# A change to a kernel

A Trainium2 kernel in raw Bass. Each change is traced through the code before it is run; then its result is given, and at the end why.

## The inputs

From the reference program:

~~~python
D_MODEL = 1024
BATCH = 1
SEQ = 128
DEPTH = 2
DEC_BATCH = 1
DEC_SEQ = 512
PAST_LEN = 128
GRID_W = 64
POOL_WINDOWS = (2, 4, 8, 16)
POOL_GROUPS = 4
POOL_GC = 128
POOL_WIDTH = POOL_GROUPS * POOL_GC
NA_HEADS = 8
NA_HEAD_DIM = 64
NA_WIDTH = NA_HEADS * NA_HEAD_DIM
NA_WIN_ROWS = 8
NA_WIN_COLS = 16
MLA_HEADS = 8
MLA_NOPE_DIM = 64
MLA_ROPE_DIM = 32
MLA_V_DIM = 64
MLA_QK_DIM = MLA_NOPE_DIM + MLA_ROPE_DIM
MLA_Q_LORA = 384
MLA_KV_LORA = 256
MLA_WIDTH = MLA_HEADS * MLA_V_DIM
N_BRANCHES = 3
BRANCH_WIDTH = 512
IN_SPLIT_SIZES = (POOL_WIDTH, NA_WIDTH, NA_WIDTH, NA_WIDTH, MLA_Q_LORA, MLA_KV_LORA, MLA_ROPE_DIM, N_BRANCHES * D_MODEL)
IN_COLS = POOL_WIDTH + 3 * NA_WIDTH + MLA_Q_LORA + MLA_KV_LORA + MLA_ROPE_DIM + N_BRANCHES * D_MODEL
N_GROUPS = 4
EXPERTS_PER_GROUP = 4
N_EXPERTS = N_GROUPS * EXPERTS_PER_GROUP
TOP_K = 2
EXPERT_FF = 256
ROPE_BASE = 10000.0
EPS = 1e-6
Q_BLOCK = 128
NEG_INF = -1e30
kernel_name = 'hybrid_diffusion_prefix_step'
~~~

The reference program's inputs, by name, type and shape:

~~~text
x_prompt: float32 [1, 128, 1024]
x_sample: float32 [1, 512, 1024]
cache_na_k: float32 [1, 2, 128, 8, 64]
cache_na_v: float32 [1, 2, 128, 8, 64]
cache_mla_ckv: float32 [1, 2, 128, 256]
cache_mla_kpe: float32 [1, 2, 128, 32]
c: float32 [1, 1024]
c_ctx: float32 [1024]
w_mod: float32 [2, 1024, 6144]
b_mod: float32 [2, 6144]
g_pre_mix: float32 [2, 1024]
g_post_mix: float32 [2, 1024]
g_pre_ffn: float32 [2, 1024]
g_post_ffn: float32 [2, 1024]
w_in: float32 [2, 1024, 5792]
w_pool: float32 [2, 4, 128, 128]
pool_scale: float32 [2, 512]
na_rpb: float32 [2, 8, 15, 31]
mla_q_norm: float32 [2, 384]
mla_w_uq: float32 [2, 384, 768]
mla_kv_norm: float32 [2, 256]
mla_w_ukv: float32 [2, 256, 1024]
w_branch: float32 [2, 3, 512, 1024]
w_out: float32 [2, 1024, 1024]
w_group_router: float32 [2, 1024, 4]
w_expert_router: float32 [2, 1024, 16]
w_exp_gate: float32 [2, 16, 1024, 256]
w_exp_up: float32 [2, 16, 1024, 256]
w_exp_down: float32 [2, 16, 256, 1024]
~~~

## The kernel

This version passes the check below. Parts that the changes do not touch are left out, as marked.

~~~python
import concourse.bass as bass
from concourse import mybir
from contextlib import ExitStack
F32 = mybir.dt.float32
F32R = mybir.dt.float32r
U32 = mybir.dt.uint32
ALU = mybir.AluOpType
ACT = mybir.ActivationFunctionType
AX_X = mybir.AxisListType.X
ds = bass.ds
P = 128
D = 1024
KD = D // P
N_CTX, N_LAT = 128, 512
T = N_CTX + N_LAT
TT = T // P
N_CACHE = 128
KEYS = T + N_CACHE
KT = KEYS // P
DEPTH = 2
# ... lines 21 to 23 left out
NH, HD = 8, 64
NM = NH * HD // P
RD = 32
QKD = HD + RD
QL, KVL = 384, 256
QT, KVT = QL // P, KVL // P
LOW = QL + KVL + RD
MOD = 6 * D
NMOD = MOD // 512
EPS = 1e-6
NG, EG = 4, 4
NE = NG * EG
FF = 256
FT = FF // P
DR = 14
POOL_W = (2, 4, 8, 16)
PADT = 8 + N_CTX + 16 + N_LAT + 8
C_AT, L_AT = 8, 8 + N_CTX + 16
BLOCK = P
NB = (2 * T + NE * (BLOCK - 1)) // BLOCK
NB += NB % 2
# ... lines 45 to 48 left out
NSLOT = 3
SLOT = 4096
# ... lines 51 to 54 left out
CONST_COLS = [("ident", P), ("tri", P), ("ones", P), ("mask", GW), ("rope", N_LAT), ("cos", 4 * RD), ("sin", 4 * RD),
              ("rev", TT * EG), ("tok", TT), ("blk", NB), ("first", NB + 1), ("behind", P),
              ("edge", 4 * 16)]
MODS = [(j, 0) for j in range(4, NMOD)] + [(j, 1) for j in range(4)]
N_NA, N_ML, N_IN = 2, 4, 6
# ... lines 60 to 63 left out
def mod_before(n):
    return n - 1 if n < N_IN else n - 2 if n >= N_IN + 2 else None
def plan_jobs():
    jobs = [("xt", t) for t in range(TT)]
# ... lines 68 to 97 left out
def plan_chunks():
# ... lines 99 to 102 left out
    chunks += mods(0, N_NA) + [(("ukv",), ("kn", NH - 1)), (("uq",), ("qm", NH - 1))] + mods(N_NA, N_IN)
# ... lines 104 to 106 left out
    chunks += [(("out", 0), ("y", TT - 1)), (("out", 1), ("y", TT - 1))] + mods(N_IN, NMOD)
    return chunks
def bass_hybrid_step(nc, x0, k_cache_t, v_cache, ckv_cache_t, kpe_cache_t, c_t, mod_aux, w_mod, w_in, w_pool,
                     pool_scale, rpb_rows, q_norm, kv_norm, w_uq, w_ukv, w_branch, w_out, w_router,
                     w_gate, w_up, w_down, consts, zeros,
                     x_res, o_nk_t, o_nv, o_ckv_t, o_kpe):
# ... lines 113 to 117 left out
    with ExitStack() as ctx:
        sems = []
        def sem(name):
            s = ctx.enter_context(nc.semaphore(name))
            sems.append(s)
            return s
        def sb(name, shape, dt=F32):
            return ctx.enter_context(nc.sbuf_tensor(name, shape, dt))
        def twins(name, n):
            with nc.sbuf_tensor(name + "_r", [P, n], F32R) as as_r:
                pass
            return sb(name, [P, n]), as_r
        ring = sb("ring", [P, NSLOT * SLOT])
        hT = sb("hT", [P, KD * T])
        ysT, ysT_r = twins("ysT", 2 * NM * T)
        NQ_W, T_W, NK_W, NV_W = NM * T, NH * DR * GW, NM * KEYS, KT * 512
        R1_W = NQ_W + T_W + NK_W + NV_W
        r1, r1_r = twins("r1", R1_W)
        PART = KD * 256
        mid, mid_r = twins("mid", 4 * PART)
        LOW_W = QT * T + KVT * KEYS
        assert LOW_W + KEYS + 2 * LOW + 4 * T <= 4 * PART
        u_sb = sb("u_sb", [P, NM * PADT])
# ... lines 141 to 146 left out
        def view(buf, at, n, **kw):
            v = buf[:, at:at + n]
            if kw:
                (name, size), = kw.items()
                v = v.rearrange(f"p ({name} z) -> p {name} z", **{name: size})
            return v
        low_t = view(mid, 0, LOW_W)
        kpeT = view(mid, LOW_W, KEYS)
        low_tm = view(mid, LOW_W + KEYS, 2 * LOW)
        pp = view(mid, LOW_W + KEYS + 2 * LOW, 4 * T)
        w_high = [view(mid_r, 2 * i * PART, PART, k=KD) for i in range(2)]
# ... lines 158 to 167 stand in the diff
        tb = view(r1, NQ_W, T_W, h=NH)
        nkT = view(r1, NQ_W + T_W, NK_W, m=NM)
        nv = view(r1, NQ_W + T_W + NK_W, NV_W, t=KT)
        qT = view(r1, 0, NH * T, h=NH)
        kT = view(r1, NH * T, NH * KEYS, h=NH)
        vm = view(r1, NH * T + NH * KEYS, KT * 512, t=KT)
        assert NH * T + NH * KEYS + KT * 512 <= R1_W
# ... lines 175 to 177 left out
        probs = [view(pp, 0, T), view(pp, T, T), view(low_tm, 0, T)]
        probT = [view(pp, 2 * T, T), view(pp, 3 * T, T)]
        c_probs, c_probT = view(pp, 0, NH * P, h=NH), view(pp, 2 * T, NH * P, h=NH)
        yT = [None, view(ysT, 0, NM * T, m=NM), view(ysT, NM * T, NM * T, m=NM)]
        u_pad = view(u_sb, 0, NM * PADT, m=NM)
        sum_a = view(ysT, NM * T, PADT)
        sum_b = view(ysT, NM * T + PADT, PADT)
        mergedT = view(hT, 0, KD * T, k=KD)
        yT[0] = view(r1, 2 * KD * T, NM * T, m=NM)
        sig = view(r1, (2 * KD + NM) * T, 2 * T, a=2)
        prod = view(r1, (2 * KD + NM + 2) * T, 2 * T, a=2)
        x2 = view(r1, KD * T, TT * D, t=TT)
        gb1 = view(u_sb, 0, 2 * D, a=2)
        bc2 = view(r1, 0, 4 * D, a=4)
        yb = view(pp, 0, 2 * D, a=2)
        h2 = view(ysT, 0, TT * D, t=TT)
        h2T = view(low_t, 0, 2 * D, a=2)
        squares = view(r1, 4 * D, D)
        tail = (2 * KD + NM + 4) * T
        st_ml = view(r1, NH * T + NH * KEYS + KT * 512, 512)
        assert NH * T + NH * KEYS + KT * 512 + 512 + 1024 <= R1_W and tail + 512 <= R1_W
        aux_na, aux_ml = view(ysT, NM * T + 2 * PADT, 1024), view(r1, R1_W - 1024, 1024)
        st_in = view(low_tm, T, 512)
        aux = [aux_na] * N_NA + [aux_ml] * (N_IN - N_NA) + [view(low_tm, 0, 1024), view(low_t, 2 * D, 1024)] * 3
# ... lines 202 to 216 stand in the diff
        where = {}
        for name, n in CONST_COLS:
            where[name] = (at, at + n)
# ... lines 220 to 227 left out
        sm_at = [0]
        def sm(n):
            a = sm_at[0]
# ... lines 231 to 237 stand in the diff
        c_max, c_sum, c_inv = sm(NH), sm(NH), sm(NH)
        negms = [negm] + [sm(1) for _ in range(2)]
        rsums = [rsum[:, i:i + 1] for i in range(3)]
        cvraw = sm(2 * KD)
        LG = NG + NE
        lg = sm(TT * LG).rearrange("p (t n) -> p t n", t=TT)
        def smt(n):
            return sm(TT * n).rearrange("p (t n) -> p t n", t=TT)
# ... lines 246 to 249 left out
        both = sm(2 * TT).rearrange("p (i n) -> p i n", n=1)
        slot1, slot2 = both[:, 0:TT, :], both[:, TT:2 * TT, :]
        place = sm(2 * TT).rearrange("p (i n) -> p i n", n=1)
        reached = view(pp, 512, 2 * TT * (NB + 1), i=2 * TT)
        in_block = view(pp, 1024, 2 * TT * NB, i=2 * TT)
        at_place = view(low_t, 0, 2 * TT * P, i=2 * TT)
        elm, big = smt(4), smt(1)
        rot = sm(RD)
        swapped = view(low_tm, T, N_LAT)
        n_e, blocks, blk_end, blk_start = sm(NE), sm(NE), sm(NE), sm(NE)
        bexp, npair_f, halves = sm(NB), sm(1), sm(NB // 2)
        bcmp = view(pp, 0, NB * NE, a=NB)
        slot_ids = ids[:, 0:2 * TT]
        blk_ids = ids[:, 16:16 + NB]
        pair_count = ids[:, 16 + NB:17 + NB]
        src_id = [ids[:, 60:61], ids[:, 61:62]]
        src_ids = sb("src_ids", [P, NB], U32)[:, :]
        pair = [ctx.enter_context(nc.psum_tensor(f"pair{i}", [P, 1024], F32)) for i in range(NPAIR)]
        opair = ctx.enter_context(nc.psum_tensor("opair", [P, 1024], F32))
        MID = 512 - T // 2
# ... lines 270 to 296 stand in the diff
        caches_out, kpe_out = sem("caches_out"), sem("kpe_out")
        q_ready = sem("q_ready")
        c_shifted, c_exped, c_scaled = sem("c_shifted"), sem("c_exped"), sem("c_scaled")
        biased, exped, scaled, pv_done, o_freed = (sem(n) for n in ("biased", "exped", "scaled", "pv_done", "o_freed"))
        merged, x2_in, gb_in, bc2_in = sem("merged"), sem("x2_in"), sem("gb_in"), sem("bc2_in")
        x2_new, h2_ready, h2_stored = sem("x2_new"), sem("h2_ready"), sem("h2_stored")
        routed_a, routed_b, chosen, slots_ready, marks_ready, blocks_ready = (
            sem(n) for n in ("routed_a", "routed_b", "chosen", "slots_ready", "marks_ready", "blocks_ready"))
        id_ready, ran_on = sem("id_ready"), sem("ran_on")
        xg_in = [sem(f"xg_in{i}") for i in range(2)]
        picked = [sem(f"picked{i}") for i in range(TT)]
        up_in = [sem(f"up_in{i}") for i in range(2)]
        down_in = [sem(f"down_in{i}") for i in range(2)]
        t_filled, t_freed, h_filled, sil_ready, hid_ready, y_filled, y_read = (
            sem(n) for n in ("t_filled", "t_freed", "h_filled", "sil_ready", "hid_ready", "y_filled", "y_read"))
# ... lines 312 to 318 stand in the diff
                eng.wait_ge(freed[PAIR_OF[key]], USE_OF[key] - 1)
            return pair[PAIR_OF[key]]
        def await_job(eng, key):
# ... lines 322 to 325 left out
        def half_source(eng, i):
            key, a, _ = HALVES[i]
            eng.wait_ge(landed[SLOT_OF[key]], 16 * FILL_OF[key])
            return view(ring, SLOT_OF[key] * SLOT, SLOT, k=KD)[:, :, a * 256:(a + 1) * 256]
        def await_mod_stored(eng, n):
            eng.wait_ge(mod_stored[n % 2], 16 * (n // 2 + 1))
        block = ctx.enter_context(nc.Block())
        @block.sync
        def _(sp):
            sp.dma_start(cst[:, :], consts).then_inc(consts_in, 16)
            sp.dma_start(cvraw, c_t).then_inc(cv_in, 16)
# ... lines 337 to 343 stand in the diff
                for g in range(2):
                    for i, c0 in enumerate((D, 0)):
                        sp.dma_start(bc1[g][:, i, :], mod_rows[g:g + 1, c0:c0 + D].partition_broadcast(P)).then_inc(signal, 16)
            sp.wait_ge(pro_stored, 16)
            load_rows(pro_bc_in)
            with sp.Fori(0, DEPTH) as L:
                def src(key):
                    kind = key[0]
                    wl = w_in[ds(L, 1)].rearrange("a (k p) n -> p (a k) n", p=P)
                    if kind == "mod":
                        j, ahead = MODS[key[1]]
                        w = w_mod[ds((L + ahead) % DEPTH, 1)].rearrange("a (k p) n -> p (a k) n", p=P)
# ... lines 356 to 362 left out
                    if kind == "ukv":
                        return w_ukv[ds(L, 1)].rearrange("a (k p) n -> p (a k) n", p=P)
                    if kind == "uq":
                        return w_uq[ds(L, 1)].rearrange("a (k p) n -> p (a k) n", p=P)
                    if kind == "gate":
                        c0 = G_AT + key[2] * D + key[1] * 512
                        return wl[:, :, c0:c0 + 512]
                    if kind == "branch":
                        w = w_branch[ds(L, 1)].rearrange("a n (k p) d -> p (a n k) d", p=P)
# ... lines 372 to 377 stand in the diff
                        n = stored[0]
                        j = MODS[n][0]
# ... lines 380 to 386 stand in the diff
                        if last_reader is None:
                            sp.wait_ge(parts_ready, HALF_OF[(before, 1)] + 1)
# ... lines 389 to 391 left out
                            store_mods(before[1])
                    s = src(key)
# ... lines 394 to 399 stand in the diff
                        if mod_before(n) is not None:
                            store_mods(mod_before(n))
# ... lines 402 to 405 left out
                        if n == N_IN:
                            store_mods(n - 1)
                            await_mod_stored(sp, n - 1)
                            await_job(sp, ("gate", KD - 1, 2))
                        sp.dma_start(aux[n][0:2], mod_aux[ds((L + ahead) % DEPTH, 1)][:, j:j + 1].rearrange("a b r n -> (a b r) n"))\
                            .then_inc(aux_in[n % 2], 16)
                sp.wait_ge(blocks_ready, 1)
                n_pairs = sp.value_load(pair_count[0:1], min_val=1, max_val=NB // 2)
                await_job(sp, ("mod", NMOD - 2))
                with sp.Fori(0, n_pairs) as it:
                    for s in range(2):
                        if s:
                            await_job(sp, ("mod", NMOD - 1))
                        e = sp.value_load(blk_ids[0:1, ds(it * 2 + s, 1)], min_val=0, max_val=NE - 1)
                        sp.wait_ge(h_filled, it * 2 + (s + 1))
                        for w, at_ in ((w_gate, 0), (w_up, 2048)):
                            sp.dma_start(w13[s][:, at_:at_ + 2048].rearrange("p (k f) -> p k f", k=KD),
                                         w[ds(L * NE + e, 1)].rearrange("a (k p) f -> p (a k) f", p=P)).then_inc(up_in[s], 16)
                        sp.wait_ge(y_filled, it * 2 + (s + 1))
                        sp.dma_start(w2s[s].rearrange("p (k f) -> p k f", k=FT),
                                     w_down[ds(L * NE + e, 1)].rearrange("a (k p) f -> p (a k) f", p=P)).then_inc(down_in[s], 16)
# ... lines 427 to 432 stand in the diff
                        sp.wait_ge(added, t + 1)
# ... lines 434 to 451 stand in the diff
                steps = [0]
                def chain(ins):
# ... lines 454 to 461 stand in the diff
                act.dma_start(view(wpool_sb, 0, NM * P, g=NM), layer(w_pool).rearrange("a g c d -> c (a g) d")).then_inc(small_in, 16)
                act.dma_start(view(router_sb, 0, KD * LG, k=KD), layer(w_router).rearrange("a (k p) n -> p (a k) n", p=P)).then_inc(small_in, 16)
                def split_high(i):
                    if i >= 2:
# ... lines 466 to 477 stand in the diff
                act.dma_start(nkT[:, :, T:KEYS], layer(k_cache_t).rearrange("a (m p) t -> p (a m) t", p=P)).then_inc(caches_in, 16)
                act.dma_start(nv[:, KT - 1, :], layer(v_cache).rearrange("a p n -> p (a n)")).then_inc(caches_in, 16)
                for t in range(TT):
                    ps = await_job(act, ("xt", t))
                    nc.scalar.copy(h_high[:, t, :], ps[:, :]).then_inc(h_high_ready, 1)
                    nc.scalar.copy(h_t[:, :, t * P:(t + 1) * P], ps[:, :].rearrange("p (k c) -> p k c", k=KD))\
                        .then_inc(freed[PAIR_OF[("xt", t)]], 1)
# ... lines 485 to 505 left out
                act.dma_start(kpeT[HD:QKD, T:KEYS], layer(kpe_cache_t).rearrange("a p t -> p (a t)")).then_inc(caches_in, 16)
                tr = layer(rpb_rows).rearrange("a q h r c -> q (a h) r c")
# ... lines 508 to 520 stand in the diff
                                         accum_out=ss2[:, 2 * t:2 * t + 1])
                    nc.scalar.activation(pp[:, QL:QL + KVL], ps[:, LMID + QL:LMID + QL + KVL], ACT.Square,
                                         accum_out=ss2[:, 2 * t + 1:2 * t + 2]).then_inc(low_sq, 1)
# ... lines 524 to 536 left out
                def attention(kind, base):
# ... lines 538 to 542 left out
                    for i in range(len(units) + LAG_PV):
# ... lines 544 to 551 left out
                        if i < len(units):
                            act.wait_ge(biased, base + i + 1)
                            if kind == "na":
                                nc.scalar.activation(probs[i % 3], probs[i % 3], ACT.Exp,
                                                     bias=negms[i % 3], accum_out=rsums[i % 3]).then_inc(exped, 1)
                            else:
# ... lines 558 to 560 left out
                                nc.scalar.activation(probs[i % 3], ps[:, MID:MID + T], ACT.Exp,
                                                     bias=negms[i % 3], scale=scale, accum_out=rsums[i % 3])\
# ... lines 563 to 580 left out
                await_mod_stored(act, 1)
                for g in range(2):
                    act.dma_start(gb1[:, g, :], mod_rows[g:g + 1, 2 * D:3 * D].partition_broadcast(P)).then_inc(gb_in, 16)
                for i, (m, n) in enumerate(MERGE):
                    ps = await_job(act, ("gate", m, n))
                    if i >= 2:
                        await_read(act, ("branch", *MERGE[i - 2]))
                    nc.scalar.activation(sig[:, i % 2, :], ps[:, MID:MID + T], ACT.Sigmoid)\
                        .then_inc(freed[PAIR_OF[("gate", m, n)]], 1)
# ... lines 590 to 595 stand in the diff
                for g in range(2):
                    act.dma_start(bc2[:, 2 * g, :], mod_rows[g:g + 1, 4 * D:5 * D].partition_broadcast(P)).then_inc(bc2_in, 16)
                    act.dma_start(bc2[:, 2 * g + 1, :], mod_rows[g:g + 1, 3 * D:4 * D].partition_broadcast(P)).then_inc(bc2_in, 16)
# ... lines 599 to 605 left out
                def root(t, count):
                    act.wait_ge(ms3, count)
                    nc.scalar.activation(rs[:, t:t + 1], rs[:, t:t + 1], ACT.Sqrt).then_inc(root3, 1)
                for t in range(TT):
                    ps = await_job(act, ("y", t))
                    if t >= 2:
                        act.wait_ge(x2_new, t - 1)
                    nc.scalar.activation(yb[:, t % 2, :], ps[:, :], ACT.Square, accum_out=ss[:, t:t + 1]).then_inc(sq3, 1)
                    root(t, 2 * t + 1)
                    act.wait_ge(x2_new, t + 1)
                    if t >= 1:
                        act.wait_ge(sq3, 2 * t)
                    nc.scalar.activation(squares, x2[:, t, :], ACT.Square,
                                         accum_out=ss[:, t:t + 1]).then_inc(sq3, 1)
                    root(t, 2 * t + 2)
# ... lines 621 to 637 stand in the diff
                    for s in range(2):
                        act.wait_ge(h_filled, it * 2 + (s + 3))
                        nc.scalar.activation(sil[:, s, :], pair[1][:, s * 512:s * 512 + FF], ACT.Silu).then_inc(sil_ready, 1)
                        act.wait_ge(y_filled, it * 2 + (s + 3))
                        act.wait_ge(yo_stored[s], it * 16 + 16)
# ... lines 643 to 650 stand in the diff
                first_gated(0)
                for t in range(TT):
# ... lines 653 to 662 stand in the diff
        @block.vector
        def _(dve):
            V = nc.vector
            dve.wait_ge(consts_in, 16)
            dve.wait_ge(pro_aux_in, 16)
            for i in range(4):
                dve.wait_ge(pro_filled, i + 1)
                V.scalar_tensor_tensor(out=pro_st[0:2, i, :], in0=pair[i // 2][0:2, (i % 2) * 512:(i % 2 + 1) * 512],
                                       scalar=float(i // 2), in1=pro_aux[0:2, i, 0:512],
# ... lines 672 to 677 stand in the diff
                def link(ins):
                    ins.then_inc(dve_step, 1)
                    steps[0] += 1
                    dve.wait_ge(dve_step, steps[0])
                def mod_rows_of(n):
                    ps = await_job(dve, ("mod", n))
                    dve.wait_ge(aux_in[n % 2], 16 * (n // 2 + 1))
                    if mod_before(n) is not None:
                        await_mod_stored(dve, mod_before(n))
                    one = 1.0 if MODS[n][0] // 2 in (1, 4) else 0.0
                    V.scalar_tensor_tensor(out=modst[n][0:2], in0=ps[0:2, 0:512], scalar=one, in1=aux[n][0:2, 0:512],
                                           op0=ALU.add, op1=ALU.add).then_inc(freed[PAIR_OF[("mod", n)]], 1)
                    await_read(dve, ("mod", n))
                    V.tensor_tensor(modst[n][0:2], modst[n][0:2], aux[n][0:2, 512:1024], ALU.mult).then_inc(mod_row, 1)
                def split_low(i):
# ... lines 693 to 710 stand in the diff
                    V.tensor_tensor(h_low[:, t, :].rearrange("p (k c) -> p k c", k=KD), h_t[:, :, t * P:(t + 1) * P],
                                    h_high[:, t, :].rearrange("p (k c) -> p k c", k=KD), ALU.subtract)\
                        .then_inc(h_parts_ready, 1)
# ... lines 714 to 739 left out
                for t in range(TT):
                    dve.wait_ge(low_sq, t + 1)
                    V.tensor_scalar(rs2[:, 2 * t:2 * t + 1], ss2[:, 2 * t:2 * t + 1], 1.0 / QL, EPS, ALU.mult, ALU.add)
                    V.tensor_scalar(rs2[:, 2 * t + 1:2 * t + 2], ss2[:, 2 * t + 1:2 * t + 2], 1.0 / KVL, EPS,
                                    ALU.mult, ALU.add).then_inc(low_ms, 1)
# ... lines 745 to 751 left out
                    if t:
# ... lines 753 to 759 left out
                        last = V.tensor_tensor(kp, kp, rot, ALU.add)
# ... lines 761 to 765 left out
                def attention(kind, base, n_mod):
                    n = 1 if kind == "na" else 2
                    def maxima(i):
                        h, t = units[i]
                        ps = await_job(dve, (kind + "s", i))
                        if kind == "na":
# ... lines 772 to 774 left out
                            V.tensor_tensor_reduce(probs[i % 3][:, 0:N_LAT], ps[:, MID:MID + N_LAT],
                                                   tb[:, h, r0 * GW:r0 * GW + N_LAT], 1.0, LEAST,
                                                   ALU.add, ALU.max, mxs[i % 2][:, 0:1])
                            V.tensor_scalar(probs[i % 3][:, N_LAT:T], ps[:, MID + N_LAT:MID + T], 1.0, LEAST,
                                            ALU.mult, ALU.max, accum_out=mxs[i % 2][:, 1:2])\
# ... lines 780 to 801 left out
                    dve.sem_inc(c_shifted, 1)
                    dve.wait_ge(c_exped, n)
                    link(V.tensor_reduce(c_sum, c_probs, AX_X, ALU.add))
# ... lines 805 to 829 left out
                for h in range(NH):
# ... lines 831 to 838 left out
                    V.tensor_tensor(qT[HD:QKD, h, N_CTX:T], qT[HD:QKD, h, N_CTX:T], swapped[HD:QKD], ALU.add)\
# ... lines 840 to 847 left out
                await_mod_stored(dve, N_IN - 1)
                split_low(N_WIN + 1)
                dve.wait_ge(g_parts_ready, KD)
                for i, (m, n) in enumerate(MERGE):
# ... lines 852 to 856 left out
                    if n:
                        await_read(dve, ("branch", m, n))
                        ins = V.tensor_tensor(mergedT[:, m, :], mergedT[:, m, :], prod[:, i % 2, :], ALU.add)
# ... lines 860 to 863 left out
                def inverse_root(t, count):
                    dve.wait_ge(sq3, count)
                    V.tensor_scalar(rs[:, t:t + 1], ss[:, t:t + 1], 1.0 / D, EPS, ALU.mult, ALU.add).then_inc(ms3, 1)
                    dve.wait_ge(root3, count)
                    link(V.reciprocal(rstd[:, t:t + 1], rs[:, t:t + 1]))
# ... lines 869 to 871 left out
                dve.wait_ge(gb_in, 32)
                dve.wait_ge(x2_in, 16)
                for t in range(TT):
                    g = min(t, 1)
                    inverse_root(t, 2 * t + 1)
                    V.scalar_tensor_tensor(out=yb[:, t % 2, :], in0=pair[PAIR_OF[("y", t)]][:, :], scalar=rstd[:, t:t + 1],
# ... lines 878 to 880 left out
                    V.tensor_tensor(x2[:, t, :], x2[:, t, :], yb[:, t % 2, :], ALU.add).then_inc(x2_new, 1)
# ... lines 882 to 884 left out
                    link(V.scalar_tensor_tensor(out=h2[:, t, :], in0=x2[:, t, :], scalar=rstd[:, t:t + 1],
                                                in1=bc2[:, 2 * g, :], op0=ALU.mult, op1=ALU.mult))
                    V.tensor_tensor(h2[:, t, :], h2[:, t, :], bc2[:, 2 * g + 1, :], ALU.add).then_inc(h2_ready, 1)
                    if t >= 2:
                        logits(t - 2)
                mod_rows_of(N_IN)
                logits(TT - 2)
                mod_rows_of(N_IN + 1)
# ... lines 893 to 910 left out
                link(V.tensor_reduce(el, ch1.rearrange("p t (g e) -> p t e g", g=NG), AX_X, ALU.add))
                link(V.reduce_max(m1, el, AX_X))
                first_max(el, oh1, m1)
                link(V.scalar_tensor_tensor(out=elm, in0=oh1, scalar=NEG, in1=el, op0=ALU.mult, op1=ALU.add))
# ... lines 915 to 921 left out
                V.tensor_tensor(chs, ch1, ch2, ALU.add).then_inc(chosen, 1)
                mod_rows_of(N_IN + 2)
                dve.wait_ge(routed_b, 2)
                V.tensor_reduce(gsum, e4, AX_X, ALU.add)
                link(V.tensor_scalar(m1, m2, 1.0, None, ALU.add))
# ... lines 927 to 934 left out
                for t in range(1, TT):
                    link(V.tensor_tensor(slots[:, t, :], pos[:, t, :], n_e, ALU.add))
                    link(V.tensor_tensor(n_e, tot[:, t, :], n_e, ALU.add))
                dve.sem_inc(freed[PAIR_OF[("cnt", 0)]], 1)
                link(V.tensor_scalar(blocks, n_e, 0.0, None, ALU.is_gt))
                for j in range(1, TT):
                    link(V.scalar_tensor_tensor(out=blocks, in0=n_e, scalar=float(j * BLOCK), in1=blocks,
                                                op0=ALU.is_gt, op1=ALU.add))
                link(V.tensor_tensor_scan(blk_end, ones[:, 0:NE], blocks, 0.0, ALU.mult, ALU.add))
                link(V.tensor_tensor(blk_start, blk_end, blocks, ALU.subtract))
                for t in range(TT):
                    last = V.scalar_tensor_tensor(out=slots[:, t, :], in0=blk_start, scalar=float(BLOCK),
                                                  in1=slots[:, t, :], op0=ALU.mult, op1=ALU.add)
# ... lines 948 to 950 left out
                V.tensor_reduce(slot1, ch1, AX_X, ALU.add)
                link(V.tensor_reduce(slot2, ch2, AX_X, ALU.add))
                n2 = [P, 2 * TT, NB + 1]
                link(V.tensor_tensor(reached, both.to_broadcast(n2), const("first").unsqueeze(1).to_broadcast(n2), ALU.is_ge))
                link(V.tensor_reduce(place, reached, AX_X, ALU.add))
                link(V.scalar_tensor_tensor(out=place, in0=place, scalar=-float(BLOCK), in1=both, op0=ALU.mult, op1=ALU.add))
                V.tensor_tensor(at_place, place.to_broadcast([P, 2 * TT, P]),
                                const("behind").unsqueeze(1).to_broadcast([P, 2 * TT, P]), ALU.is_equal)
                link(V.tensor_tensor(in_block, reached[:, :, 0:NB], reached[:, :, 1:NB + 1], ALU.subtract))
                for k in range(2):
                    half = in_block[:, k * TT:(k + 1) * TT, :]
                    ins = V.tensor_tensor(half, half, const("tok").unsqueeze(2).to_broadcast([P, TT, NB]), ALU.mult)
                ins.then_inc(marks_ready, 1)
                V.tensor_copy(slot_ids.unsqueeze(2), both).then_inc(slots_ready, 1)
                link(V.tensor_tensor(bcmp, blk_end.unsqueeze(1).to_broadcast([P, NB, NE]),
                                     const("blk").unsqueeze(2).to_broadcast([P, NB, NE]), ALU.is_le))
                link(V.tensor_reduce(bexp, bcmp, AX_X, ALU.add))
                link(V.tensor_scalar(bexp, bexp, float(NE - 1), None, ALU.min))
                V.tensor_copy(blk_ids, bexp)
                link(V.tensor_scalar(halves, const("blk")[:, 0:NB:2], blk_end[:, NE - 1:NE], None, ALU.is_lt))
                link(V.tensor_reduce(npair_f, halves, AX_X, ALU.add))
                V.tensor_copy(pair_count, npair_f).then_inc(blocks_ready, 1)
                mod_rows_of(N_IN + 3)
                mod_rows_of(N_IN + 4)
                ps = await_job(dve, ("list", 0))
                V.tensor_copy(src_ids, ps[:, 0:NB]).then_inc(freed[PAIR_OF[("list", 0)]], 1)
                dve.sem_inc(t_filled, 2)
                dve.sem_inc(h_filled, 2)
                dve.sem_inc(y_filled, 2)
                mod_rows_of(N_IN + 5)
                dve.sem_inc(t_freed, 1)
                dve.sem_inc(hid_ready, 3)
# ... lines 983 to 985 left out
                def hidden(b, s):
                    dve.wait_ge(sil_ready, b + 2)
                    V.tensor_tensor(hid[:, s, :], sil[:, s, :], pair[1][:, s * 512 + FF:s * 512 + 2 * FF], ALU.mult)\
                        .then_inc(hid_ready, 1)
                dve.wait_ge(blocks_ready, 1)
                n_pairs = dve.value_load(pair_count[0:1], min_val=2, max_val=NB // 2)
                transposed(0, 0)
                with dve.Fori(0, n_pairs - 1) as it:
# ... lines 994 to 1000 left out
                dve.wait_ge(gb_in, 64)
                def mix(t):
                    a, b = picks[t][:, 0, :], picks[t][:, 1, :]
                    dve.wait_ge(gated, t + 1)
                    dve.wait_ge(picked[t], 32)
                    V.scalar_tensor_tensor(out=a, in0=b, scalar=gate2[:, t, :], in1=a, op0=ALU.mult, op1=ALU.add)\
                        .then_inc(mixed, 1)
                mix(0)
                for t in range(TT):
                    a = picks[t][:, 0, :]
# ... lines 1011 to 1013 left out
                    V.scalar_tensor_tensor(out=a, in0=a, scalar=rstd[:, t:t + 1], in1=gb2[:, min(t, 1), :],
                                           op0=ALU.mult, op1=ALU.mult).then_inc(normed, 1)
                dve.wait_ge(normed, TT)
                V.tensor_tensor(x2[:, TT - 1, :], x2[:, TT - 1, :], a, ALU.add).then_inc(x2_new, 1)
                dve.wait_ge(x2_new, TT + 1)
                dve.sem_inc(layer_done, 1)
# ... lines 1020 to 1022 left out
        def _(pool):
            G = nc.gpsimd
            pool.wait_ge(consts_in, 16)
            with pool.Fori(0, DEPTH) as L:
                steps = [0]
                def link(ins):
                    ins.then_inc(pool_step, 1)
# ... lines 1030 to 1035 stand in the diff
                                    h_high[:, t, :].rearrange("p (k c) -> p k c", k=KD), ALU.subtract)\
                        .then_inc(h_parts_ready, 1)
                pool.wait_ge(bias_in, 32)
                tbr = r1[:, NQ_W:NQ_W + T_W].rearrange("p (r c) -> p r c", c=GW)
                G.tensor_tensor(tbr, tbr, const("mask").unsqueeze(1).to_broadcast([P, NH * DR, GW]), ALU.add)\
# ... lines 1041 to 1043 left out
                for g, w in enumerate(POOL_W):
                    u = u_pad[:, g, :]
                    link(G.tensor_tensor(sum_a[:, 1:PADT], u[:, 0:PADT - 1], u[:, 1:PADT], ALU.add))
                    cur, nxt, lo, hi = sum_a, sum_b, 1, PADT
                    for d in (1, 2, 4)[:g]:
                        link(G.tensor_tensor(nxt[:, lo + d:hi - d], cur[:, lo:hi - 2 * d], cur[:, lo + 2 * d:hi], ALU.add))
# ... lines 1050 to 1069 left out
                n_pairs = pool.value_load(pair_count[0:1], min_val=1, max_val=NB // 2)
                with pool.Fori(0, n_pairs) as it:
                    for s in range(2):
                        pool.wait_ge(t_filled, it * 2 + (s + 1))
                        pool.sem_inc(ran_on, 1)
                        G.tensor_copy(src_id[s], src_ids[:, ds(it * 2 + s, 1)]).then_inc(id_ready, 1)
                        pool.wait_ge(id_ready, it * 2 + (s + 1))
                        pool.sem_inc(ran_on, 1)
# ... lines 1078 to 1081 left out
                pool.sem_inc(ran_on, 1)
                for t in range(TT):
                    for k in range(2):
                        i = k * TT + t
                        pool.indirect_dma_start(picks[t][:, k, :], None, expert_out,
                                                bass.IndirectOffsetOnAxis(ap=slot_ids[:, i:i + 1], axis=0))\
                            .then_inc(picked[t], 16)
                for t in range(TT):
                    pool.wait_ge(picked[t], 32)
                for t in range(TT - 1):
                    pool.wait_ge(normed, t + 1)
                    G.tensor_tensor(x2[:, t, :], x2[:, t, :], picks[t][:, 0, :], ALU.add).then_inc(added, 1)
                pool.wait_ge(added, TT - 1)
                pool.dma_reset()
                pool.sem_inc(layer_done, 1)
# ... lines 1097 to 1099 left out
        def _(pe):
            pe.wait_ge(cv_ready, 1)
            pe.wait_ge(consts_in, 16)
            for i in range(4):
                pe.wait_ge(pro_in[i], 16)
                for k in range(KD):
                    last = nc.tensor.matmul(pair[i // 2][0:2, (i % 2) * 512:(i % 2 + 1) * 512], cvec[:, k, :],
                                            pro_w[i][:, k, :], start=k == 0, stop=k == KD - 1)
                last.then_inc(pro_filled, 1)
            pe.wait_ge(pro_rows, 4)
            with pe.Fori(0, DEPTH) as L:
                def chunk(key, k, n):
                    pe.wait_ge(landed[SLOT_OF[key]], 16 * FILL_OF[key])
                    return view(ring, SLOT_OF[key] * SLOT, k * n, k=k)
# ... lines 1114 to 1156 left out
                for t in range(TT):
                    pe.wait_ge(h_ready, t + 1)
                    turned(("xt", t), [(hb[:, t % 2, k * P:(k + 1) * P], k * P) for k in range(KD)])
# ... lines 1160 to 1174 left out
                await_read(pe, ("xt", TT - 1))
# ... lines 1176 to 1253 left out
                w = chunk(("uq",), QT, 1024)
# ... lines 1255 to 1300 left out
                def list_tokens(_):
                    pe.wait_ge(marks_ready, 1)
                    ps = pair_for(pe, ("list", 0))
                    for i in range(2 * TT):
                        last = mm(ps[:, 0:NB], at_place[:, i, :], in_block[:, i, :], i == 0, i == 2 * TT - 1)
# ... lines 1306 to 1309 left out
                for n in range(NMOD - 3, NMOD):
# ... lines 1311 to 1314 left out
                n_pairs = pe.value_load(pair_count[0:1], min_val=2, max_val=NB // 2)
# ... lines 1316 to 1343 left out
                with pe.Fori(0, n_pairs - 1) as it:
# ... lines 1345 to 1357 left out
                pe.sem_inc(layer_done, 1)
                pe.wait_ge(go["pe"], 1)
                pe.sem_clear(go["pe"])
def kernel(**inputs):
# ... lines 1362 to 1368 left out
    ar["x0"] = np.concatenate([a["x_prompt"][0], a["x_sample"][0]])
    ar["k_cache_t"] = a["cache_na_k"][0].reshape(DEPTH, N_CACHE, NH * HD).transpose(0, 2, 1)
# ... lines 1371 to 1386 left out
    uq = a["mla_w_uq"].reshape(DEPTH, QL, NH, QKD)
# ... lines 1388 to 1439 left out
~~~

## The check

Each version is built for the chip and then run in the instruction-level simulator with its race detector on. The run must end, and the outputs must be finite and agree with the reference within bounds. A version can fail by a data race, a semaphore race, a deadlock, NaN or inf, wrong values, a read of memory that it has not written, or a refusal by the build. The simulator fills memory that was never written with NaN and refuses most reads of bytes that still belong to an earlier tile.

## Change 1, to the kernel above

~~~diff
--- before.py
+++ after.py
@@ -158,10 +158,10 @@
         w_low = [view(mid_r, (2 * i + 1) * PART, PART, k=KD) for i in range(2)]
         h_high, h_low = view(ysT_r, 0, TT * D, t=TT), view(r1_r, NQ_W, TT * D, t=TT)
         g_high, g_low = view(r1_r, 0, KD * T, k=KD), view(r1_r, KD * T, KD * T, k=KD)
-        xt = view(ysT, 0, TT * D, t=TT)
+        xt = view(r1, KD * T, TT * D, t=TT)
         bc1 = [view(hT, 2 * D, 2 * D, a=2),
                view(r1, 13 * D, 2 * D, a=2)]
-        assert 12 * D + 4 * FF <= 13 * D and 15 * D <= R1_W
+        assert 12 * D + 4 * FF <= 13 * D and 15 * D <= R1_W and KD * T == 5 * D
         hb = view(pp, 0, 2 * D, a=2)
         h_t = view(hT, 0, KD * T, k=KD)
         nqT = view(r1, 0, NQ_W, m=NM)
@@ -202,15 +202,15 @@
         modst = [st_in] * N_NA + [st_ml] * (N_IN - N_NA) + [view(r1, tail, 512), view(pp, 2 * D, 512)] * 3
         w13 = [view(ring, (1 - s) * 6144, 4096) for s in range(2)]
         w2s = [view(ring, (1 - s) * 6144 + 4096, 2048) for s in range(2)]
-        pro_w = [view(ring, i * SLOT, SLOT, k=KD) for i in range(3)] + [view(r1, 0, SLOT, k=KD)]
-        pro_aux = view(r1, SLOT, 4 * 1024, a=4)
-        pro_st = view(r1, 2 * SLOT, 4 * 512, a=4)
+        pro_w = [view(ring, i * SLOT, SLOT, k=KD) for i in range(3)] + [view(hT, 0, SLOT, k=KD)]
+        pro_aux = view(ysT, 0, 4 * 1024, a=4)
+        pro_st = view(mid, 0, 4 * 512, a=4)
         xg = view(r1, 0, 2 * D, a=2)
         xgT = view(r1, 2 * D, 2 * D, a=2)
         yo = view(r1, 10 * D, 2 * D, a=2)
         sil = view(r1, 12 * D, 2 * FF, a=2)
         hid = view(r1, 12 * D + 2 * FF, 2 * FF, a=2)
-        gb2 = view(u_sb, 0, 2 * D, a=2)
+        gb2 = view(hT, 0, 2 * D, a=2)
         picks = [view(ysT, 2 * t * D, 2 * D, a=2) if t < 2 else view(r1, (0, 2, 10)[t - 2] * D, 2 * D, a=2) for t in range(TT)]
         assert 10 * D >= 2 * KD * T and 12 * D + 4 * FF <= R1_W
         at = 0
@@ -231,7 +231,7 @@
             sm_at[0] += n
             assert sm_at[0] <= 1000
             return small[:, a:a + n]
-        ss, rs, rstd = sm(8), sm(8), sm(8)
+        ss, ssx, rs, rstd = sm(8), sm(8), sm(8), sm(8)
         ss2, rs2, rstd2 = sm(12), sm(12), sm(12)
         mx, negm, rsum, rinv = sm(2), sm(1), sm(3), sm(2)
         mxs = [mx, sm(2)]
@@ -270,27 +270,28 @@
         TMID = 512 - 2 * P
         KMID = 512 - KEYS // 2
         LMID = 512 - LOW // 2
+        spare = 2 * T // BLOCK
         mod_rows = nc.dram_tensor("mod_rows", [2, MOD], F32).ap()
         h2_rows = nc.dram_tensor("h2_rows", [T, D], F32).ap()
         expert_out = nc.dram_tensor("expert_out", [NB * BLOCK, D], F32).ap()
-        consts_in, x_copied, cv_in, cv_ready = (
-            ctx.enter_context(nc.semaphore(n)) for n in ("consts_in", "x_copied", "cv_in", "cv_ready"))
+        consts_in, x_loaded, x_stored, cv_in, cv_ready = (
+            ctx.enter_context(nc.semaphore(n)) for n in ("consts_in", "x_loaded", "x_stored", "cv_in", "cv_ready"))
         pro_in = [ctx.enter_context(nc.semaphore(f"pro_in{i}")) for i in range(4)]
-        pro_aux_in, pro_filled, pro_step, pro_rows, pro_stored, pro_bc_in = (
-            ctx.enter_context(nc.semaphore(n)) for n in ("pro_aux_in", "pro_filled", "pro_step", "pro_rows", "pro_stored", "pro_bc_in"))
+        pro_aux_in, pro_filled, pro_step, pro_rows, pro_stored, pro_bc_in, x_squared = (
+            ctx.enter_context(nc.semaphore(n)) for n in ("pro_aux_in", "pro_filled", "pro_step", "pro_rows", "pro_stored", "pro_bc_in", "x_squared"))
         layer_done = ctx.enter_context(nc.semaphore("layer_done"))
         go = {e: ctx.enter_context(nc.semaphore("go_" + e)) for e in ("pe", "act", "dve", "pool")}
         filled = [sem(f"filled{i}") for i in range(NPAIR)]
         freed = [sem(f"freed{i}") for i in range(NPAIR)]
         landed = [sem(f"landed{i}") for i in range(NSLOT)]
         aux_in = [sem(f"aux_in{i}") for i in range(2)]
-        mod_row, bc_in, x_in = sem("mod_row"), sem("bc_in"), [sem(f"x_in{i}") for i in range(TT)]
+        mod_row, bc_in = sem("mod_row"), sem("bc_in")
         mod_stored = [sem(f"mod_stored{i}") for i in range(2)]
         bias_in, bias_masked, caches_in, small_in, kpe_in = (sem(n) for n in ("bias_in", "bias_masked", "caches_in", "small_in", "kpe_in"))
         pooled, pool_step, kpe_copied = (sem(n) for n in ("pooled", "pool_step", "kpe_copied"))
         dve_step, act_step = sem("dve_step"), sem("act_step")
         ms_ready, root_ready = sem("ms_ready"), sem("root_ready")
-        sq_ready, h_ready = sem("sq_ready"), sem("h_ready")
+        h_ready = sem("h_ready")
         high_ready, parts_ready, h_high_ready, h_parts_ready, g_high_ready, g_parts_ready = (
             sem(n) for n in ("high_ready", "parts_ready", "h_high_ready", "h_parts_ready", "g_high_ready", "g_parts_ready"))
         low_sq, low_ms, low_root, low_scaled = sem("low_sq"), sem("low_ms"), sem("low_root"), sem("low_scaled")
@@ -312,7 +313,7 @@
         yo_stored = [sem(f"yo_stored{i}") for i in range(2)]
         rows_zeroed = sem("rows_zeroed")
         gated, normed, added = sem("gated"), sem("normed"), sem("added")
-        mixed, x_stored, sq3, ms3, root3 = (sem(n) for n in ("mixed", "x_stored", "sq3", "ms3", "root3"))
+        mixed, sq3, ms3, root3 = (sem(n) for n in ("mixed", "sq3", "ms3", "root3"))
         assert [s.num for s in sems] == list(range(sems[0].num, sems[-1].num + 1))
         def pair_for(eng, key):
             if USE_OF[key] > 1:
@@ -337,7 +338,8 @@
             for i in range(4):
                 sp.dma_start(pro_w[i], w_mod[0, :, i * 512:(i + 1) * 512].rearrange("(k p) n -> p k n", p=P)).then_inc(pro_in[i], 16)
             sp.dma_start(pro_aux[0:2], mod_aux[0, 0:4].rearrange("b r n -> r b n")).then_inc(pro_aux_in, 16)
-            sp.dma_start(x_res, x0).then_inc(x_copied, 16)
+            sp.dma_start(xt, x0.rearrange("(t p) d -> p t d", p=P)).then_inc(x_loaded, 16)
+            sp.dma_start(x_res, x0).then_inc(x_stored, 16)
             sp.wait_ge(pro_rows, 4)
             sp.dma_start(mod_rows[:, 0:4 * 512].rearrange("r (b n) -> r b n", b=4), pro_st[0:2]).then_inc(pro_stored, 16)
             def load_rows(signal):
@@ -372,6 +374,13 @@
                         return w[:, 4 * key[2]:4 * key[2] + 4, key[1] * 512:(key[1] + 1) * 512]
                     w = w_out[ds(L, 1)].rearrange("a (k p) n -> p (a k) n", p=P)
                     return w[:, :, key[1] * 512:(key[1] + 1) * 512]
+                def zero_spare_blocks():
+                    spare_blocks = expert_out.rearrange("(b p) d -> b p d", p=P)
+                    n_zeroed = (NB - spare) - L * (NB - spare - 1)
+                    with sp.Fori(0, n_zeroed) as b:
+                        sp.dma_start(spare_blocks[ds(b + spare, 1)].rearrange("a p d -> p (a d)"), zeros).then_inc(rows_zeroed, 16)
+                    with sp.Fori(0, L * (NB - spare - 1) + 1):
+                        sp.sem_inc(rows_zeroed, 16)
                 stored = [0]
                 def store_mods(upto):
                     while stored[0] <= upto:
@@ -380,7 +389,6 @@
                         sp.wait_ge(mod_row, n + 1)
                         sp.dma_start(mod_rows[:, j * 512:(j + 1) * 512], modst[n][0:2]).then_inc(mod_stored[n % 2], 16)
                         stored[0] += 1
-                sp.wait_ge(x_in[TT - 1], 16)
                 for i, (key, _) in enumerate(chunks):
                     if i >= NSLOT:
                         before, last_reader = chunks[i - NSLOT]
@@ -394,6 +402,8 @@
                     k, n = s.shape[1], s.shape[2]
                     dst = view(ring, SLOT_OF[key] * SLOT, k * n, k=k)
                     sp.dma_start(dst, s).then_inc(landed[SLOT_OF[key]], 16)
+                    if key[0] == "uq":
+                        zero_spare_blocks()
                     if key[0] == "mod":
                         n = key[1]
                         j, ahead = MODS[n]
@@ -427,6 +437,7 @@
                 store_mods(NMOD - 1)
                 for n in (NMOD - 2, NMOD - 1):
                     await_mod_stored(sp, n)
+                sp.wait_ge(picked[TT - 1], 32)
                 load_rows(bc_in)
                 for t in range(TT):
                     if t < TT - 1:
@@ -434,18 +445,24 @@
                     else:
                         sp.wait_ge(x2_new, TT + 1)
                     sp.dma_start(x_res[t * P:(t + 1) * P, :], x2[:, t, :]).then_inc(x_stored, 16)
-                sp.wait_ge(x_stored, 16 * TT)
                 sp.wait_ge(bc_in, 64)
                 sp.wait_ge(layer_done, 4)
                 sp.sem_clear(range(sems[0].num, sems[-1].num + 1))
                 sp.sem_clear(layer_done)
                 for e in ("pe", "act", "dve", "pool"):
                     sp.sem_inc(go[e], 1)
+            sp.wait_ge(x_stored, 16 + DEPTH * 16 * TT)
         @block.scalar
         def _(act):
+            def token_squares(t):
+                nc.scalar.activation(mid[:, (3 + t) * D:(4 + t) * D], xt[:, t, :], ACT.Square, accum_out=ssx[:, t:t + 1])\
+                    .then_inc(x_squared, 1)
             act.wait_ge(cv_in, 16)
             nc.scalar.activation(cols[:, 0:2 * KD], cvraw, ACT.Silu).then_inc(cv_ready, 1)
-            act.wait_ge(x_copied, 16)
+            act.wait_ge(x_loaded, 16)
+            for t in range(TT):
+                token_squares(t)
+            act.wait_ge(x_squared, TT)
             with act.Fori(0, DEPTH) as L:
                 def layer(t):
                     return t[ds(L, 1)]
@@ -454,8 +471,6 @@
                     ins.then_inc(act_step, 1)
                     steps[0] += 1
                     act.wait_ge(act_step, steps[0])
-                for t in range(TT):
-                    act.dma_start(xt[:, t, :], x_res[t * P:(t + 1) * P, :]).then_inc(x_in[t], 16)
                 act.dma_start(cols[:, 2 * KD:2 * KD + NM], layer(pool_scale).rearrange("a p n -> p (a n)")).then_inc(small_in, 16)
                 act.dma_start(lown[:, 0:QT], layer(q_norm).rearrange("a p n -> p (a n)")).then_inc(small_in, 16)
                 act.dma_start(lown[:, QT:QT + KVT], layer(kv_norm).rearrange("a p n -> p (a n)")).then_inc(small_in, 16)
@@ -466,12 +481,6 @@
                         await_job(act, HALVES[i - 2][2])
                     w = half_source(act, i)
                     nc.scalar.copy(w_high[i % 2], w).then_inc(high_ready, 1)
-                for t in range(TT):
-                    act.wait_ge(x_in[t], 16)
-                    if t >= 2:
-                        act.wait_ge(sq_ready, t - 1)
-                    nc.scalar.activation(pp[:, t % 2 * D:(t % 2 + 1) * D], xt[:, t, :],
-                                         ACT.Square, accum_out=ss[:, t:t + 1]).then_inc(sq_ready, 1)
                 act.wait_ge(ms_ready, 1)
                 nc.scalar.activation(rs[:, 0:TT], rs[:, 0:TT], ACT.Sqrt).then_inc(root_ready, 1)
                 act.wait_ge(pro_stored, 16)
@@ -508,13 +517,6 @@
                 tb4 = tb.rearrange("p h (r c) -> p h r c", c=GW)
                 act.dma_start(tb4[0:GW], tr[:, :, 1:1 + DR, :]).then_inc(bias_in, 16)
                 act.dma_start(tb4[GW:P], tr[:, :, 0:DR, :]).then_inc(bias_in, 16)
-                out_blocks = expert_out.rearrange("(b p) d -> b p d", p=P)
-                spare = 2 * T // BLOCK
-                n_zeroed = (NB - spare) - L * (NB - spare - 1)
-                with act.Fori(0, n_zeroed) as b:
-                    act.dma_start(out_blocks[ds(b + spare, 1)].rearrange("a p d -> p (a d)"), zeros).then_inc(rows_zeroed, 16)
-                with act.Fori(0, L * (NB - spare - 1) + 1):
-                    act.sem_inc(rows_zeroed, 16)
                 for t in range(TT):
                     ps = await_job(act, ("low", t))
                     nc.scalar.activation(pp[:, 0:QL], ps[:, LMID:LMID + QL], ACT.Square,
@@ -590,6 +592,7 @@
                     if i % 2 and N_WIN + 2 + i // 2 < len(HALVES):
                         split_high(N_WIN + 2 + i // 2)
                 await_job(act, ("gate", KD - 1, 2))
+                act.wait_ge(x_stored, L * (16 * TT) + 16)
                 act.dma_start(x2, x_res.rearrange("(t p) d -> p t d", p=P)).then_inc(x2_in, 16)
                 for n in (N_IN - 2, N_IN - 1):
                     await_mod_stored(act, n)
@@ -621,17 +624,20 @@
                     if t:
                         tail_transposed(t - 1)
                 tail_transposed(TT - 1)
+                await_mod_stored(act, N_IN)
+                await_mod_stored(act, N_IN + 1)
+                for g in range(2):
+                    act.dma_start(gb2[:, g, :], mod_rows[g:g + 1, 5 * D:6 * D].partition_broadcast(P)).then_inc(gb_in, 16)
                 act.wait_ge(routed_a, 1)
                 nc.scalar.activation(e4, e4, ACT.Exp).then_inc(routed_b, 1)
                 act.wait_ge(routed_a, 2)
                 nc.scalar.activation(m2, m2, ACT.Exp).then_inc(routed_b, 1)
-                await_mod_stored(act, N_IN)
-                await_mod_stored(act, N_IN + 1)
                 act.wait_ge(rows_zeroed, 16 * (NB - spare + 1))
                 act.sem_inc(sil_ready, 1)
                 act.sem_inc(y_read, 3)
                 for s in range(2):
                     act.sem_inc(yo_stored[s], 16)
+                out_blocks = expert_out.rearrange("(b p) d -> b p d", p=P)
                 act.wait_ge(blocks_ready, 1)
                 n_pairs = act.value_load(pair_count[0:1], min_val=1, max_val=NB // 2)
                 with act.Fori(0, n_pairs) as it:
@@ -643,8 +649,6 @@
                         nc.scalar.copy(yo[:, s, :], (pair[2], opair)[s][:, :]).then_inc(y_read, 1)
                         act.wait_ge(y_read, it * 2 + (s + 4))
                         act.dma_start(out_blocks[ds(it * 2 + s, 1)].rearrange("a p d -> p (a d)"), yo[:, s, :]).then_inc(yo_stored[s], 16)
-                for g in range(2):
-                    act.dma_start(gb2[:, g, :], mod_rows[g:g + 1, 5 * D:6 * D].partition_broadcast(P)).then_inc(gb_in, 16)
                 def first_gated(t):
                     act.wait_ge(picked[t], 32)
                     nc.scalar.mul(picks[t][:, 0, :], picks[t][:, 0, :], gate1[:, t, :]).then_inc(gated, 1)
@@ -653,10 +657,17 @@
                     if t + 1 < TT:
                         first_gated(t + 1)
                     act.wait_ge(mixed, t + 1)
-                    nc.scalar.activation(hT[:, (t % 2) * D:(t % 2 + 1) * D], picks[t][:, 0, :], ACT.Square,
+                    nc.scalar.activation((hT, ysT)[t % 2][:, 4 * D:5 * D], picks[t][:, 0, :], ACT.Square,
                                          accum_out=ss[:, t:t + 1]).then_inc(sq3, 1)
                     root(t, 2 * TT + t + 1)
+                    if t:
+                        act.wait_ge(added, t)
+                        token_squares(t - 1)
+                act.wait_ge(x2_new, TT + 1)
+                await_mod_stored(act, NMOD - 1)
+                token_squares(TT - 1)
                 act.wait_ge(root3, 3 * TT)
+                act.wait_ge(x_squared, L * TT + 2 * TT)
                 act.sem_inc(layer_done, 1)
                 act.wait_ge(go["act"], 1)
                 act.sem_clear(go["act"])
@@ -672,6 +683,7 @@
                                        op0=ALU.add, op1=ALU.add).then_inc(pro_step, 1)
                 dve.wait_ge(pro_step, i + 1)
                 V.tensor_tensor(pro_st[0:2, i, :], pro_st[0:2, i, :], pro_aux[0:2, i, 512:1024], ALU.mult).then_inc(pro_rows, 1)
+            dve.wait_ge(x_squared, TT)
             dve.wait_ge(pro_bc_in, 64)
             with dve.Fori(0, DEPTH) as L:
                 steps = [0]
@@ -693,18 +705,17 @@
                     dve.wait_ge(high_ready, i + 1)
                     w = half_source(dve, i)
                     V.tensor_tensor(w_low[i % 2], w, w_high[i % 2], ALU.subtract).then_inc(parts_ready, 1)
-                dve.wait_ge(sq_ready, TT)
-                V.tensor_scalar(rs[:, 0:TT], ss[:, 0:TT], 1.0 / D, EPS, ALU.mult, ALU.add).then_inc(ms_ready, 1)
+                V.tensor_scalar(rs[:, 0:TT], ssx[:, 0:TT], 1.0 / D, EPS, ALU.mult, ALU.add).then_inc(ms_ready, 1)
                 dve.wait_ge(root_ready, 1)
                 link(V.reciprocal(rstd[:, 0:TT], rs[:, 0:TT]))
                 for t in range(TT):
-                    dve.wait_ge(x_in[t], 16)
                     rows = bc1[min(t, 1)]
                     if t >= 2:
                         await_job(dve, ("xt", t - 2))
                     link(V.scalar_tensor_tensor(out=hb[:, t % 2, :], in0=xt[:, t, :], scalar=rstd[:, t:t + 1],
                                                 in1=rows[:, 0, :], op0=ALU.mult, op1=ALU.mult))
                     V.tensor_tensor(hb[:, t % 2, :], hb[:, t % 2, :], rows[:, 1, :], ALU.add).then_inc(h_ready, 1)
+                dve.wait_ge(x_stored, L * (16 * TT) + 16)
                 for t in range(TT - 2, TT):
                     dve.wait_ge(h_high_ready, t + 1)
                     await_read(dve, ("xt", t))
@@ -1030,6 +1041,9 @@
                     steps[0] += 1
                     pool.wait_ge(pool_step, steps[0])
                 for t in range(TT - 2):
+                    if t == 2:
+                        pool.wait_ge(x_stored, L * (16 * TT) + 16)
+                        pool.sem_inc(ran_on, 1)
                     pool.wait_ge(h_high_ready, t + 1)
                     await_read(pool, ("xt", t))
                     G.tensor_tensor(h_low[:, t, :].rearrange("p (k c) -> p k c", k=KD), h_t[:, :, t * P:(t + 1) * P],
~~~

### Trace

1. Hunks in order.
- `xt` moves from ysT to r1[5120:10240], with an assert.
- `pro_w[3]` goes to hT[0:4096], `pro_aux` to ysT[0:4096], `pro_st` to mid[0:2048], `gb2` to hT[0:2048].
- `ssx` is added, 8 columns of small.
- `spare` moves up. `x_loaded`, `x_squared` and `x_stored` are created outside `sems`. `x_copied`, `x_in` and `sq_ready` go.
- sync: loads xt once, zeroes spare blocks after the "uq" chunk, waits `picked[TT - 1]` before `load_rows`, and waits for x stores only at the end.
- scalar: `token_squares` in the prologue and at the layer tail, the per-layer load and squares removed, an `x_stored` wait before x2's load, gb2 loaded earlier, dump moved to hT/ysT[4D:5D].
- vector: waits `x_squared` once, reads `ssx`, waits `x_stored` before its h_low tiles.
- gpsimd: waits `x_stored` at t == 2.

2. Sizes. T = 640, D = 1024, TT = 5. R1_W = 2560+7168+3072+3072 = 15872. KD*T = 5120 = 5*D, so the assert holds and `xt` is exactly `x2`, r1[5120:10240]. mid is 4*2048 = 8192 columns; the last dump (7D:8D) ends at 8192. hT and ysT are 5120 columns each, so 4D:5D fits. `ssx` adds 32 bytes per partition inside `small`; some `smt` lines are left out, so the assert at 1000 cannot be totalled, and growth is only 8 columns.

3. Prologue. pro_w[3] in hT is read by PE; bc1[0] = hT[2D:4D] is loaded after `sp.wait_ge(pro_rows, 4)` and `pro_stored`, so PE has finished. bc1[1] is r1[13D:15D], clear of xt. pro_st is mid[0:2048] and the dumps are mid[3072:8192]: disjoint. The ring chunk loads lost the `x_in` wait, but sync still waited `pro_rows` 4, which covers PE's reads of pro_w[0..2].

4. Can layer 0 overwrite pro_st during its store? w_high[0] is mid[0:2048], written by `split_high(0)`. In the printed act code nothing between the definition and `act.wait_ge(pro_stored, 16)` calls it. w_low[0] is mid[2048:4096], w_high[1] mid[4096:6144], and hb lies in pp, mid[5568:7616]; these meet the dumps, and both writers waited: act on `x_squared` TT, dve on the same before the loop.

5. First norm. dve reads `ssx` and `xt`. In layer 0 `x_squared` 5 proves act read xt after `x_loaded` 16, so the load has landed. In layer 1 ssx comes from the tail: act waits `x_squared` at L*5+10 = 10 before `layer_done`, and dve passes through its go. x_squared is never cleared: 5, 10, 15 match the formula.

6. h_low over xt. h_low tile t starts at r1 2560+1024t: t=0 2560:3584, t=1 3584:4608, t=2 4608:5632, t=3 5632:6656, t=4 6656:7680. Tile 2 meets xt[0], tile 3 xt[0] and xt[1], tile 4 xt[1] and xt[2]. Tile 2 needs `h_high_ready` 3, from the xt 2 job after dve's `h_ready` 3, so xt[0..2] have been read. Each later tile reaches only earlier rows. But could the previous layer's store still be reading x2? gpsimd waits `L * (16 * TT) + 16` before t=2, and dve before t=3 and 4: 16 at L=0, 96 at L=1, and no more than that many increments have been issued by then. The full total is demanded, so partial increments cannot satisfy it, as the Trainium skill's DMA page requires.

7. Other early writes to r1. The k-cache DMA goes to nkT[:, m, 640:768], starting at 9728+640 = 10368, above 10240. nv's last tile is 15360:15872, above bc1[1]. tb (2560:9728) also covers h_low; the waits before its DMA are left out. nkT's first projected columns touch xt[4] but come from projections of the finished h.

8. x_res order. x0's copy adds 16; act waits 16+80L before loading x2, so it sees the earlier stores landed. This load also rewrites r1's x2 region after those stores read it. Layer stores follow `added` or `x2_new`, hence follow x2_in. The last wait is 16+160 = 176. Because x_stored is outside the cleared range, clearing with stores in flight harms nothing.

9. Zeroing on sync. NB = 3312//128 = 25, made even 26; spare = 10. At L=0, 16 DMAs plus one sem_inc give 17*16; at L=1, one DMA plus 16 sem_incs give 17*16. act waits 16*(26-10+1) = 272, the total, before writing expert blocks. Blocks 10 to 25 fit. "uq" occurs once per layer. Layer 1's rewrite of block 10 follows the gathers, since gpsimd waits every `picked` before the barrier. `out_blocks` is redefined on act before use.

10. gb2 earlier. MODS n=6 and 7 are j=10 and 11, columns 5D:6D; the two `await_mod_stored` calls precede the DMA. hT held mergedT, last read for the y jobs, all awaited by act. Is gb_in's 32 ambiguous? gb2 is issued after act saw dve's x2_new, which follows dve's wait for 32; no. A hang? act now waits for mods 6 and 7 stored before serving routed_a. Sync stores 6 at chunk mod 8 and 7 at chunk mod 9; the slot for 9 needs PE's mod 6. dve runs `mod_rows_of(N_IN)` and `N_IN + 1` before the routing maths, and neither uses routed_b. The chain moves, though PE's exact order and four sync lines are left out.

11. Tail squares. At iteration t act waits `added` t, which needs normed t, hence root(t-1), issued already: for t=1 root(0), for t=4 root(3). No cycle. Row 4 waits x2_new 6. Dump overlaps: row 0 at 3072:4096 starts exactly where aux at low_t 2D ends; row 1 at 4096:5120 meets aux[10] (low_tm, 4224:5248), read by dve before the mixes act waited for; row 3 ends at 7168, below modst[11] at 7616:8128; row 4 (7168:8192) meets it, and `await_mod_stored(act, NMOD - 1)` closes that.

12. ss dump. hT[4D:5D] avoids gb2 (0:2D) and bc1[0] (2D:4D). ysT[4D:5D] avoids picks[0] and picks[1], which end at 4D; h2's row there was stored before the gathers that act waited for. Successive dumps to hT are separated by root's ms3 wait, which follows sq3.

13. `sp.wait_ge(picked[TT - 1], 32)` depends only on gpsimd's unconditional gathers; sync has already issued the weight loads for every pair. `ran_on` merely counts, with no wait on it printed. The new compute operands on act and dve are SBUF fp32, legal.

14. Weighing: no fault was found. The riskiest access is h_low tile 2 over xt[0] while the previous layer's x store may still read it, closed by `pool.wait_ge(x_stored, L * (16 * TT) + 16)`. What remains is left-out lines: small's total, the waits before tb, and PE's order at mods 6 and 7. The forecast is a pass.

Verdict before the run: it passes the check (chance of passing: 84 in 100).

### Result

The version passed the check.

## Why change 1 passed

A near version failed with a data race:

~~~text
RaceCondition: Single-core race (core 0)
WRITE(r1_r) without proper synchronization with prior op READ(r1) that updates x_stored to 32, but this WRITE only waited on x_stored >= 16. The prior op is SDMA packets on HWDGE queue of SP (qSPDynamicHW) engines 0,1,2,3,4,5,6,7,8,9,10,11,12,13,14,15 (#146 on engine 0).
Prior Instruction I-489 :  SP DMACopy wait:S[added]>=1 out=[dt.float32@out_x_res_set:[[1024, 128], [1, 1024]]] in=[dt.float32@r1_set+5120:[[15872, 128], [1, 1024]]] queue=qSPDynamicHW mode=Copy oob_is_err=True cce_op=AluOpType.bypass single_packet=False ant_dge_precooked=True  update:S[x_stored]+=16
[cut]
~~~

From that version to this one:

~~~diff
--- before.py
+++ after.py
@@ -1042,4 +1042,7 @@
                     pool.wait_ge(pool_step, steps[0])
                 for t in range(TT - 2):
+                    if t == 2:
+                        pool.wait_ge(x_stored, L * (16 * TT) + 16)
+                        pool.sem_inc(ran_on, 1)
                     pool.wait_ge(h_high_ready, t + 1)
                     await_read(pool, ("xt", t))
~~~

The easiest place to break is the lower part of the split `h`. `h_low` tile 2 occupies `r1[4608:5632]`. The change puts `xt` on the same bytes as `x2`, so row 0 is `r1[5120:6144]`. It also removes the layer-end `sp.wait_ge(x_stored, 16 * TT)`, which used to hold the next layer until every row store had landed. `layer_done` does not stand in for it: it shows the engines done, not the SP stores.

In layer 1 Pool therefore needs its own wait before tile 2: `pool.wait_ge(x_stored, L * (16 * TT) + 16)`, which is 96. That is 16 for the `x0` copy plus 80 for the five row stores.

The near version lacks exactly that wait. Its message names I-489, the store that reads `r1_set+5120` and takes `x_stored` to 32, against a write of `r1_r` covered only to 16. That 16 fits the layer 0 waits on act and on the vector engine. The printed part of the message does not name the writer. The repair adds only Pool's wait before tile 2 and a count on `ran_on`, and the vector engine waits 96 itself before tiles 3 and 4, so the write is Pool's tile 2.

The deciding rule is in the Trainium skill's DMA page: only the full semaphore count shows that a DMA is complete. The message applies it.

On a chip. No chip run of this version is shown, and a pass in the simulator leaves that open.

The trace in hindsight. The forecast was right. Step 6 decided it: tile 2 at 4608:5632 against row 0 at 5120:6144, with 16 required in layer 0 and 96 in layer 1. The pass settles, for the simulator, the doubts step 14 left open: the total of `small`, the waits before `tb`, and PE's order around mods 6 and 7. Steps 2, 7 and 10 rested partly on left-out lines and said so. The near run confirms the access that step 14 ranked riskiest, and shows that the waits on the vector and scalar engines do not protect Pool's write.

To carry over. When a change drops a layer-end wait for DMA stores and reuses their source buffer, list each engine's first write to those bytes in the next layer and check that it is ordered after the full store count for that layer.
